# A change to a kernel

A Trainium2 kernel in raw Bass. Each change is traced through the code before it is run; then its result is given, and at the end why.

## The inputs

From the reference program:

~~~python
D_MODEL = 1024
BATCH = 1
SEQ = 256
DEPTH = 2
DEC_BATCH = 8
DEC_SEQ = 4
PAST_LEN = 2048
PAGE_SIZE = 128
GLA_HEADS = 4
GLA_DK = D_MODEL // 2
GLA_DV = D_MODEL
GLA_HDK = GLA_DK // GLA_HEADS
GLA_HDV = GLA_DV // GLA_HEADS
GLA_GATE_RANK = 16
GLA_TAU = 16.0
GLA_CHUNK = 64
GLA_SPLITS = [GLA_DK, 2 * GLA_DK, 2 * GLA_DK + GLA_DV, 2 * GLA_DK + 2 * GLA_DV]
GLA_IN = 2 * GLA_DK + 2 * GLA_DV + GLA_GATE_RANK
D_RNN = 1280
RG_BLOCKS = 8
RG_BLOCK = D_RNN // RG_BLOCKS
CONV_W = 4
RG_C = 8.0
PEER_HEADS = 8
PEER_NKEYS = 128
PEER_N = PEER_NKEYS * PEER_NKEYS
PEER_DQ = 256
PEER_DHALF = PEER_DQ // 2
PEER_TOPK = 16
PEER_TOKEN_BLOCK = 256
EPS = 1e-6
N_GLA = (DEPTH + 1) // 2
N_RG = DEPTH // 2
kernel_name = 'hybrid_gla_rglru_peer_step'
~~~

The reference program's inputs, by name, type and shape:

~~~text
x_prompt: float32 [1, 256, 1024]
x_sample: float32 [8, 4, 1024]
c_prompt: float32 [1, 1024]
c_sample: float32 [8, 1024]
state_gla: float32 [1, 8, 4, 128, 256]
state_rglru_h: float32 [1, 8, 1280]
state_rglru_conv: float32 [1, 8, 3, 1280]
ada_w: float32 [2, 1024, 6144]
ada_b: float32 [2, 6144]
norm_mix_g: float32 [2, 1024]
norm_ffn_g: float32 [2, 1024]
gla_w_in: float32 [1, 1024, 3088]
gla_w_gate2: float32 [1, 16, 512]
gla_b_gate: float32 [1, 512]
gla_onorm_g: float32 [1, 256]
gla_w_out: float32 [1, 1024, 1024]
rg_w_in: float32 [1, 1024, 2560]
rg_conv_w: float32 [1, 4, 1280]
rg_conv_b: float32 [1, 1280]
rg_w_a: float32 [1, 8, 160, 160]
rg_b_a: float32 [1, 1280]
rg_w_x: float32 [1, 8, 160, 160]
rg_b_x: float32 [1, 1280]
rg_lambda: float32 [1, 1280]
rg_w_out: float32 [1, 1280, 1024]
peer_w_q: float32 [2, 1024, 2048]
peer_sub_keys: float32 [2, 8, 2, 128, 128]
peer_u: float32 [2, 16384, 1024]
peer_v: float32 [2, 16384, 1024]
final_norm_g: float32 [1024]
~~~

## The kernel

This version passes the check below. Parts that the changes do not touch are left out, as marked.

~~~python
from contextlib import ExitStack
import concourse.bass as bass
from concourse import mybir
F32 = mybir.dt.float32
F32R = mybir.dt.float32r
U32 = mybir.dt.uint32
BF16 = mybir.dt.bfloat16
ALU = mybir.AluOpType
ACT = mybir.ActivationFunctionType
AX_X = mybir.AxisListType.X
P = 128
D = 1024
KD = D // P
SEQ = 256
NB, NT = 8, 4
T = SEQ + NB * NT
NSEQ = 1 + NB
EPS = 1e-6
HEADS, HDV = 4, 256
CH = 64
NCH = SEQ // CH
# ... lines 22 to 24 left out
RT = DR // P
PH, TOPK, NKEY = 8, 16, 128
SLOTS = PH * TOPK
GROUPS = SEQ // 2
LATE = GROUPS // 2
EARLY = NKEY - LATE
POOL_LOWS = 56
PICKS = PH // 4 * TOPK
GRING = 3
GUSES = [len(range(b, 2 * PICKS, GRING)) for b in range(GRING)]
def spread(first, step):
    at = {}
# ... lines 37 to 43 left out
RING = 4
# ... lines 45 to 67 left out
for _c in range(NKEY):
    U0_ITEMS.append(("u", _c))
    for _g, _b in enumerate(ADA_BODIES):
        if _c - _b in ADA_AT:
            U0_ITEMS.append(("ada", (ADA_FIRST + _g) * KD + ADA_AT.index(_c - _b)))
U0_AT = {item: at for at, item in enumerate(U0_ITEMS)}
MIX_ADA = {j: [] for j in range(24)}
for _a in range(24):
    MIX_ADA[_a // 4 * 3 + max(0, _a % 4 - 1)].append(16 + _a)
MIX_ITEMS = []
# ... lines 78 to 86 stand in the diff
MIX_MODS = {10: 2, 16: 3, 20: 4}
U_LOADS = (len(U0_ITEMS), NKEY)
STREAM, SPLIT, LOWS, BANKED, RAW = {}, {}, {}, {}, {}
_n = _m = _l = _u = _r = 0
for _name, _c, _kind in SEGMENTS:
    STREAM[_name], SPLIT[_name], LOWS[_name], BANKED[_name], RAW[_name] = _n, _m, _l, _u, _r
    _n += {"ada_a": 0, "gla_in": len(MIX_ITEMS), "rg_in": len(RG_ITEMS), "uv0": len(U0_ITEMS) + NKEY}.get(_name, _c)
    _m += _c if _kind == "split" else 0
    _l += (_c - POOL_LOWS if _name[:2] == "uv" else _c) if _kind == "split" else 0
    _u += 0 if _name[:3] == "ada" else {"uv0": EARLY, "uv1": EARLY, "gla_out": 0, "rg_out": 0}.get(_name, _c)
    _r += _c if _name[:3] == "ada" else 0
def u_load(lay, c):
    at = U0_AT["u", c] if lay == 0 else c
    return at % RING, (STREAM[f"uv{lay}"] // RING + at // RING + 1) * 16
def mix_load(kind, c):
    at = MIX_AT[kind, c]
    return at % RING, (STREAM["gla_in"] // RING + at // RING + 1) * 16
def rg_load(kind, c):
    at = RG_AT[kind, c]
    return at % RING, (STREAM["rg_in"] // RING + at // RING + 1) * 16
def ada_load(a):
    at = U0_AT["ada", a]
# ... lines 109 to 114 left out
def build_step(nc, xt, ct, par, con, ada, gla_in, w_lr, w_gate2, gla_out, wq, keys, u_tab, u_rows, v_tab, rg_in, gates,
               rg_out, rg_tail, gla_state, h_state, conv_state,
               y_out, gla_p_out, gla_s_out, h_out, conv_p_out, conv_s_out):
    with ExitStack() as ctx:
        def sb(name, shape, dt=F32):
            return ctx.enter_context(nc.sbuf_tensor(name, shape, dt))
        def sem(name):
            return ctx.enter_context(nc.semaphore(name))
        hid_hi = sb("hid_hi", [P, KD, T], F32R)
        hid_lo = sb("hid_lo", [P, KD, T], F32R)
        raw = sb("raw", [P, RING, D])
        w_hi = sb("w_hi", [P, 2, D], F32R)
        w_lo = sb("w_lo", [P, 2, D], F32R)
        oh_lo = sb("oh_lo", [P, 2, 2, NKEY], F32R)
        oh_eq = sb("oh_eq", [P, 2, 2, NKEY], BF16)
        sel_w = sb("sel_w", [P, 2, T], F32R)
        sel_i = sb("sel_i", [P, 2, T])
        mod = sb("mod", [P, 2, 6, KD, NSEQ])
        parm = sb("parm", [P, PAR_N])
        const = sb("const", [P, 2 * P])
# ... lines 135 to 141 stand in the diff
            n = 1
            for d in dims:
                n *= d
# ... lines 145 to 158 left out
        hid = area(32256, KD, T)
        mean, root, newt = area(31392, T), area(31680, T), area(31968, T)
# ... lines 161 to 190 left out
        yb = area(2880, RT, T)
# ... lines 192 to 195 left out
        mult = xb
# ... lines 197 to 200 left out
        sp = area(21056, 9, RT)
# ... lines 202 to 233 left out
        def pcol(name, a=0, b=None):
            lo, hi = PAR_COLS[name]
            return parm[:, lo + a:hi if b is None else lo + b]
# ... lines 237 to 240 left out
        pu = ctx.enter_context(nc.psum_tensor("pu", [P, 4, 512], F32))
        pm = ctx.enter_context(nc.psum_tensor("pm", [P, 4, 512], F32))
        raw_full = [sem(f"raw_full{s}") for s in range(RING)]
        first_in = [sem(f"first_in{n}") for n in range(KD)]
# ... lines 245 to 250 stand in the diff
        split_used = sem("split_used")
        raw_used = sem("raw_used")
        gate_used = sem("gate_used")
        pu_evac = sem("pu_evac")
# ... lines 255 to 260 left out
        smp_low = sem("smp_low")
# ... lines 262 to 280 left out
        swa_ready = sem("swa_ready")
        scaled_ready = sem("scaled_ready")
        mix_added = sem("mix_added")
        vec = sem("vec")
        act_own = sem("act_own")
        (consts_in, ones_set, cond_ready, side_in, sq_ready, sum_ready, mean_ready, root_ready, hid_ready, hh_ready,
         hl_ready) = [sem(n) for n in (
            "consts_in", "ones_set", "cond_ready", "side_in", "sq_ready", "sum_ready", "mean_ready", "root_ready",
            "hid_ready", "hh_ready", "hl_ready")]
        (lr_ready, lrt_ready, z_ready, absz_ready, minz_ready, log_ready, cum_ready, exps_ready, dend_ready,
         edend_ready, ke_ready, q_ready, qk_ready, tr_ready, tr_evac, sc_ready, sc_masked, qm_zero, qm_ready,
         kem_ready, os_ready, os_evac, o_ready, o_evac, ds_ready, s_new, st_in, st_used, stn_ready, st_out,
         omean_ready, oroot_ready, oinv_ready, osc_ready, otr_ready, og_ready, og_low, gla_p_done) = [sem(n) for n in (
# ... lines 294 to 298 left out
        (rg_side, conv_vec, conv_own, conv_ready, tanh_ready, exp_a_ready, sqrt_ready, sp_ready, gelu_y, lame_ready, hs_ready,
         gate_evac, gx_ready, h_ready, hg_pool, hg_ready) = [
            sem(n) for n in ("rg_side", "conv_vec", "conv_own", "conv_ready", "tanh_ready", "exp_a_ready", "sqrt_ready",
                             "sp_ready", "gelu_y", "lame_ready", "hs_ready", "gate_evac", "gx_ready", "h_ready", "hg_pool",
# ... lines 303 to 310 left out
        HIGH_BEFORE = {"gla_in": 0, "gla_out": KD + 1, "wq0": 2 * KD + 2, "rg_in": 3 * KD + 3, "rg_out": 4 * KD + 4,
# ... lines 312 to 319 left out
        NORM_OF = {0: "gla_in", 1: "wq0", 2: "rg_in", 3: "wq1"}
# ... lines 321 to 325 left out
        def freed(eng, name, c, first_half=False):
            if first_half:
                eng.wait_ge(lo_pool, c + (int(name[2]) * POOL_LOWS + 1))
            else:
                eng.wait_ge(lo_done, c + (LOWS[name] + 1 - (POOL_LOWS if name[:2] == "uv" else 0)))
# ... lines 331 to 350 left out
        def _(sp_):
# ... lines 352 to 354 left out
            for n, name in enumerate(order):
# ... lines 356 to 381 left out
                elif name[:2] == "uv":
# ... lines 383 to 393 left out
                    else:
                        with sp_.Fori(1, (POOL_LOWS + RING) // RING) as i:
                            for s in range(RING):
                                freed(sp_, name, i * RING - RING + s, first_half=True)
                                sp_.dma_start(raw[:, s, :], u_tab[lay, i * RING + s]).then_inc(raw_full[s], 16)
                        with sp_.Fori((POOL_LOWS + RING) // RING, NKEY // RING) as i:
                            for s in range(RING):
                                freed(sp_, name, i * RING - RING + s)
                                sp_.dma_start(raw[:, s, :], u_tab[lay, i * RING + s]).then_inc(raw_full[s], 16)
                    def v_load(first, last):
                        with sp_.Fori(first, last) as i:
                            for s in range(RING):
                                freed(sp_, name, i * RING + (NKEY - RING + s))
                                sp_.dma_start(raw[:, s, :], v_tab[lay, i * RING + s]).then_inc(raw_full[s], 16)
# ... lines 408 to 412 left out
                elif total > RING:
                    with sp_.Fori(1, total // RING) as i:
                        for s in range(RING):
                            freed(sp_, name, i * RING - RING + s)
                            sp_.dma_start(raw[:, s, :], srcs[name][i * RING + s]).then_inc(raw_full[s], 16)
            for two in range(KD // 2):
                sp_.wait_ge(out_ready, 2 * two + 2)
                sp_.dma_start(y_out[:, 2 * two:2 * two + 2, :], hid[:, 2 * two:2 * two + 2, :]).then_inc(y_done, 16)
            sp_.wait_ge(y_done, 16 * KD // 2)
        @block.gpsimd
        def _(pool):
            def norm_samples(n, lay, j_shift):
                h_s = hid[:, :, SEQ:T].rearrange("p k (b t) -> p k b t", b=NB)
                x_s = x[:, :, SEQ:T].rearrange("p k (b t) -> p k b t", b=NB)
                root_s = root[:, SEQ:T].rearrange("p (b t) -> p b t", b=NB).unsqueeze(1).to_broadcast([P, KD, NB, NT])
# ... lines 428 to 430 left out
                pool.wait_ge(sum_ready, n + 1)
# ... lines 432 to 434 left out
                pool.tensor_tensor(h_s, h_s, root_s, ALU.mult).then_inc(smp_own, 1)
                pool.wait_ge(smp_own, 2 * n + 2)
# ... lines 437 to 445 stand in the diff
                pool.wait_ge(smp_low, 2 + 2 * lay)
                pool.wait_ge(x_out, 16 * (lay + 1))
# ... lines 448 to 452 left out
                def early_low(i, s, slot):
                    pool.wait_ge(hi_done, i * RING + (m0 + s + 1))
                    pool.tensor_tensor(w_lo[:, s % 2, :], raw[:, slot, :], w_hi[:, s % 2, :].bitcast(F32),
                                       ALU.subtract).then_inc(lo_pool, 1)
# ... lines 457 to 463 left out
                def pick(n):
                    b, rows = n % GRING, n % PICKS
# ... lines 466 to 471 left out
                    pool.indirect_dma_start(picked[b], None, u_rows if n < PICKS else v_rows,
                                            bass.IndirectOffsetOnAxis(ap=pick_id[:, rows:rows + 1], axis=0)).then_inc(picked_in[b], 16)
# ... lines 474 to 480 left out
                pool.wait_ge(split_used, m0 + EARLY - 1)
# ... lines 482 to 490 left out
                firsts(0, True)
                with pool.Fori(1, GROUPS // 2) as i:
# ... lines 493 to 498 stand in the diff
                pool.dma_start(s_in[:, b, :], gla_state[b]).then_inc(st_in, 16)
            pool.wait_ge(exps_ready, 2)
# ... lines 501 to 523 left out
            pool.memset(ones, 1.0).then_inc(ones_set, 1)
# ... lines 525 to 534 left out
            pool.wait_ge(pu_evac, BANKED["rg_in"] + RT)
# ... lines 536 to 573 left out
        def _(act):
            own = [0]
            def link(ins):
                own[0] += 1
                ins.then_inc(act_own, 1)
                act.wait_ge(act_own, own[0])
# ... lines 580 to 588 left out
            def ada_half(g, half, acc):
# ... lines 590 to 593 left out
                act.activation(ada_row[:], acc[:, half * P:half * P + P], ACT.Copy).then_inc(ada_row_ready, 1)
            def ada_bias(g, turned):
                act.wait_ge(ada_tr, 2 * g + 2)
                for kk in range(KD):
                    at = kk % 2 * P + kk // 2 * 32
                    last = act.activation(mod[:, g // 6, g % 6, kk, :], turned[:, at:at + NSEQ], ACT.Identity,
                                          bias=pcol("ada_b", g * KD + kk, g * KD + kk + 1))
# ... lines 601 to 607 left out
            def high(s4, s2, full):
                act.wait_ge(raw_full[s4], full)
                act.activation(w_hi[:, s2, :], raw[:, s4, :], ACT.Copy).then_inc(hi_done, 1)
            def project(name, dest):
                total, m0, n0 = counts[name], SPLIT[name], STREAM[name]
                def group(i, first):
                    for s in range(2 if first else 0, 4):
                        act.wait_ge(split_used, i * 4 + (m0 + s - 1))
                        if not (first and s < 2):
                            act.activation(dest[:, i * 4 + (s - 2), :], pu[:, (s - 2) % 4, 0:T], ACT.Copy).then_inc(pu_evac, 1)
# ... lines 618 to 622 left out
                for s in range(2):
                    act.wait_ge(split_used, m0 + total - 1 + s)
                    act.activation(dest[:, total - 2 + s, :], pu[:, 2 + s, 0:T], ACT.Copy).then_inc(pu_evac, 1)
            def next_high(n, c):
                m, n0 = SPLIT[NORM_OF[n]], STREAM[NORM_OF[n]]
                if m + c >= 2:
                    act.wait_ge(split_used, m + c - 1)
                if n == 0:
                    slot, full = mix_load("w", c)
                    high(slot, c, full)
# ... lines 633 to 649 stand in the diff
                    act.activation(hid_hi[:, kk, 0:SEQ], hid[:, kk, 0:SEQ], ACT.Identity,
                                   bias=mod[:, lay, j_shift, kk, 0:1]).then_inc(hh_ready, 1)
            def out_ahead(name):
                for c in range(2):
                    act.wait_ge(split_used, SPLIT[name] + c - 1)
                    high(c, c, (STREAM[name] // RING + 1) * 16)
            def project_out(name, n):
                m0, n0 = SPLIT[name], STREAM[name]
                for c in range(2, KD):
                    act.wait_ge(split_used, m0 + c - 1)
# ... lines 660 to 666 left out
            def peer(lay):
# ... lines 668 to 673 left out
                for n in range(9):
                    act.wait_ge(s_ready, lay * 9 + n + 1)
                    act.activation(scor[n // 4][:, 4 * (n % 4):4 * (n % 4) + 4, :],
                                   pm[:, n % 4, :].rearrange("p (a n) -> p a n", a=4), ACT.Copy).then_inc(s_evac, 1)
# ... lines 678 to 682 left out
                m0, g0 = SPLIT[name], lay * GROUPS
                full0 = (STREAM[name] // RING + 1) * 16
                def gelu(tile, s):
                    act.activation(acts[:, bass.ds(tile, 1), :], pu[:, s % 4, 0:SEQ].unsqueeze(1),
                                   ACT.Gelu_apprx_tanh).then_inc(pu_evac, 1)
                def gelu_in_place(s):
                    act.activation(pu[:, s % 4, 0:SEQ], pu[:, s % 4, 0:SEQ], ACT.Gelu_apprx_tanh).then_inc(u_gelu, 1)
# ... lines 690 to 699 left out
                def u_early_ada(c):
                    act.wait_ge(split_used, m0 + c - 1)
                    slot, full = u_load(0, c)
# ... lines 703 to 706 left out
                def second_hot(i, s, first):
                    for r in range(2):
                        if not (first and s == 0):
                            act.wait_ge(oh_used, i * 8 + (g0 + 2 * s + r - 1))
                        for t in range(2):
                            last = act.activation(oh_b[:, r, t, :], iota, ACT.Abs, scale=-1.0,
                                                  bias=sel_i[:, 1, bass.ds(i * 16 + (4 * s + 2 * r + t), 1)])
                        last.then_inc(abs_done, 1)
                        act.wait_ge(abs_done, i * 8 + (g0 + 2 * s + r + 1))
                        act.activation(oh_b[:, r], oh_b[:, r].bitcast(F32), ACT.Relu, bias=1.0,
                                       scale=-1.0).then_inc(ob_act, 1)
# ... lines 718 to 729 left out
                def u_late_ada(n):
# ... lines 731 to 737 left out
                    slot, full = u_load(0, c)
# ... lines 739 to 762 left out
                def sample_step(c):
# ... lines 764 to 767 left out
                    if c == SGELU_AT:
                        act.wait_ge(dot_done, (lay + 1) * PICKS)
                        act.activation(pick_g, pick_u, ACT.Gelu_apprx_tanh).then_inc(sgelu_ready, 1)
                    for n in MIX_SCALE_AT.get(c, ()):
# ... lines 772 to 774 left out
                        act.activation(src if n else mix_acc, src, ACT.Identity,
                                       scale=pick_wa[:, n:n + 1]).then_inc(scaled_ready, 1)
# ... lines 777 to 791 left out
                    with act.Fori(1, LATE // 4) as i:
                        u_late(i, False)
# ... lines 794 to 800 stand in the diff
                for half in range(2):
                    act.wait_ge(v_bank, lay * 3 + 2 * half + 1)
                    act.activation(v_tok_out[:, 2 * half, :], pm[:, 2 * half, :], ACT.Copy).then_inc(v_evac_act, 1)
# ... lines 804 to 806 left out
            act.wait_ge(consts_in, 32)
            root_table()
            ada_half(0, 0, pu[:, ADA_BANK[0], :])
            norm_root(0)
            ada_half(0, 1, pu[:, ADA_BANK[0], :])
# ... lines 812 to 817 left out
            def evac(n):
                act.wait_ge(tr_ready, n + 1)
                kind, c, bank = TR[n]
                rows, width = 64, 256 if kind == "kes" else 512
                dst = {"v0": lambda: v_tok[:, c, 0:512], "v1": lambda: v_tok[:, c, 512:1024], "ke": lambda: ke_tok[:, c, :],
                       "vs": lambda: v_s, "kes": lambda: ke_s}[kind]()
                act.activation(dst, pm[0:rows, bank, 0:width], ACT.Copy).then_inc(tr_evac, 1)
            def o_copy(c):
                act.wait_ge(o_ready, c + 1)
                act.activation(o_sq[c], pm[:, O_BANK[c], :], ACT.Square)
                act.activation(o_tok[c], pm[:, O_BANK[c], :], ACT.Copy).then_inc(o_evac, 1)
            def gate_step(j):
                if j == 5:
                    act.wait_ge(lr_ready, 1)
                    act.activation(lr_t, pm[0:RANK, 0, 0:T], ACT.Copy).then_inc(lrt_ready, 1)
# ... lines 833 to 840 left out
                if j == 8:
                    act.activation(e_neg, e_neg, ACT.Ln, bias=1.0).then_inc(log_ready, 1)
# ... lines 843 to 853 left out
            for j in range(24):
                if j >= 2:
                    out_tile(j - 2)
                    ring_at, full = mix_load("w", j)
# ... lines 858 to 866 left out
                if j == 20:
# ... lines 868 to 871 left out
                    act.activation(o_s, pu[:, 3, 0:HDV], ACT.Copy).then_inc(os_evac, 1)
# ... lines 873 to 875 left out
                if j == 22:
# ... lines 877 to 879 left out
                    act.activation(o_root, o_mean, ACT.Abs_reciprocal_sqrt).then_inc(oroot_ready, 1)
                    act.wait_ge(oinv_ready, 1)
                    for n in range(2 * NCH + 1):
                        part = o_s if n == 2 * NCH else o_tok[n // 2][:, n % 2 * HDV:n % 2 * HDV + HDV]
                        act.activation(part, part, ACT.Identity, scale=o_root[:, n:n + 1]).then_inc(osc_ready, 1)
            m_out = SPLIT["gla_out"]
            out_tile(22)
            act.wait_ge(split_used, m_out - 1)
            high(0, 0, (STREAM["gla_out"] // RING + 1) * 16)
            out_tile(23)
            act.wait_ge(split_used, m_out)
            for kk in range(KD):
                if kk == 3:
                    act.wait_ge(og_ready, KD + 2)
                    act.activation(hid_hi[:, :, SEQ:T], gt[:, :, SEQ:T], ACT.Copy).then_inc(hh_ready, 1)
                act.wait_ge(og_ready, OG_AT[kk] + 1)
                act.activation(hid_hi[:, kk, 0:SEQ], gt[:, kk, 0:SEQ], ACT.Copy).then_inc(hh_ready, 1)
# ... lines 897 to 907 left out
            act.wait_ge(mod_ready, 12)
            norm_high(2, 1, 0)
# ... lines 910 to 916 stand in the diff
                high(at, c % 2, full)
            def sigmoids(gate, dst, bias):
                for o in range(RT):
                    act.wait_ge(gate_used, gate * RT + o + 1)
                    act.activation(dst[:, o, :], pm[:, (gate * RT + o) % 4, 0:T], ACT.Sigmoid,
                                   bias=pcol(bias, o, o + 1)).then_inc(gate_evac, 1)
            def tanhs(first, last):
                for o in range(first, last):
                    act.activation(mult[:, o, :], g_r[:, o, :], ACT.Tanh, scale=sp[:, 7, o:o + 1]).then_inc(tanh_ready, 1)
            for c in range(2, 15):
                rg_step(c)
# ... lines 928 to 952 stand in the diff
            for kk in range(KD):
                if kk == 2:
# ... lines 955 to 959 left out
                act.activation(hid_hi[:, kk, :], yb[:, kk, :], ACT.Copy).then_inc(hh_ready, 1)
# ... lines 961 to 969 left out
        def _(pe):
# ... lines 971 to 980 left out
            def square_sum(n, kk):
                pe.wait_ge(sq_ready, n * KD + kk + 1)
                last = mm(pm[:, 0, 0:T], ones, hid[:, kk, :], start=(kk == 0), stop=(kk == KD - 1))
                if kk == KD - 1:
                    last.then_inc(sum_ready, 1)
            def ada_chunk(a, slot, full, acc):
                kk = a % KD
                pe.wait_ge(raw_full[slot], full)
# ... lines 989 to 1041 left out
            def peer(lay):
# ... lines 1043 to 1066 left out
                m0, n0, u0, l0, g0 = SPLIT[name], lay * NKEY, BANKED[name], LOWS[name], lay * GROUPS
# ... lines 1068 to 1183 left out
            def turns(n):
# ... lines 1185 to 1194 left out
                else:
                    for h in range(HEADS):
                        rows = slice(h // 2 * 32, h // 2 * 32 + 32)
# ... lines 1198 to 1238 left out
            def gla_piece(j):
# ... lines 1240 to 1263 left out
                if j == 15:
# ... lines 1265 to 1270 left out
                    for h in range(HEADS):
                        rows = slice(h // 2 * 32, h // 2 * 32 + 32)
# ... lines 1273 to 1373 left out
            def rg_gate(gate):
                pe.wait_ge(conv_ready, 1)
                for c in range(4 * gate, 4 * gate + 4):
                    sg, part = c // 2 % 2, c % 2
                    slot, full = rg_load("g", c)
# ... lines 1379 to 1396 left out
            for o in range(KD):
# ... lines 1398 to 1410 left out
                last.then_inc(split_used, 1)
# ... lines 1412 to 1416 left out
            pe.wait_ge(ones_set, 3)
# ... lines 1418 to 1420 left out
        def _(dve):
            own = [0]
            tt_, ts, stt = dve.tensor_tensor, dve.tensor_scalar, dve.scalar_tensor_tensor
            def link(ins):
                own[0] += 1
                ins.then_inc(vec, 1)
                dve.wait_ge(vec, own[0])
# ... lines 1428 to 1433 left out
            def low(m, s4, s2, l2=None):
                dve.wait_ge(hi_done, m + 1)
                tt_(w_lo[:, s2 if l2 is None else l2, :], raw[:, s4, :], w_hi[:, s2, :].bitcast(F32), ALU.subtract).then_inc(lo_done, 1)
# ... lines 1437 to 1443 left out
            def next_low(n, c):
                low(SPLIT[NORM_OF[n]] + c, mix_load("w", c)[0] if n == 0 else c, c)
            def moving_low(src, name):
                dve.wait_ge(hh_ready, HIGH_BEFORE[name] + 1)
                tt_(hid_lo[:], src, hid_hi[:].bitcast(F32), ALU.subtract).then_inc(hl_ready, 1)
            def norm_inverse(n):
                dve.wait_ge(sum_ready, n + 1)
                ts(mean, pm[:, 0, 0:T], 1.0 / D, EPS, ALU.mult, ALU.add).then_inc(mean_ready, 1)
                dve.wait_ge(mean_ready, n + 1)
                dve.wait_ge(root_ready, n + 1)
                link(tt_(newt, root, root, ALU.mult))
                link(stt(newt, newt, -0.5, mean, ALU.mult, ALU.mult))
                stt(root, newt, 1.5, root, ALU.add, ALU.mult).then_inc(inv_ready, 1)
                dve.wait_ge(inv_ready, n + 1)
            def norm_coef(n, gain, lay, j_shift):
                stt(coef[:], mod[:, lay, j_shift + 1], 1.0, bc(gain, P, KD, NSEQ), ALU.add,
                    ALU.mult).then_inc(coef_ready, 1)
                dve.wait_ge(coef_ready, n + 1)
            def norm_apply(n, lay, j_shift):
                name, shift = NORM_OF[n], lambda kk: mod[:, lay, j_shift, kk, 0:1]
# ... lines 1464 to 1476 stand in the diff
                    next_low(0, 0)
                for kk in range(KD - 2 if n else 0, KD):
# ... lines 1479 to 1481 left out
            def inverse_root(r, m, t):
                link(tt_(t, r, r, ALU.mult))
                link(stt(t, t, -0.5, m, ALU.mult, ALU.mult))
                link(stt(r, t, 1.5, r, ALU.add, ALU.mult))
            def residual(kk, mixed, x_in, lay, j_gate):
                stt(x[:, kk, 0:SEQ], mixed[:, 0:SEQ], mod[:, lay, j_gate, kk, 0:1], x_in[:, kk, 0:SEQ], ALU.mult, ALU.add)
                part = newt[:, kk * 32:kk * 32 + 32]
                link(tt_(part.rearrange("p (b t) -> p b t", b=NB), mixed[:, SEQ:T].rearrange("p (b t) -> p b t", b=NB),
                         bc(mod[:, lay, j_gate, kk, 1:NSEQ], P, NB, NT), ALU.mult))
                tt_(x[:, kk, SEQ:T], x_in[:, kk, SEQ:T], part, ALU.add).then_inc(x_ready, 1)
# ... lines 1492 to 1498 left out
            def out_rows(name, n, lay, j_gate):
                m0 = SPLIT[name]
                for c in range(2, KD):
# ... lines 1502 to 1504 left out
                    dve.wait_ge(split_used, m0 + c - 1)
                    residual(c - 2, pu[:, (c - 2) % 4, 0:T], x, lay, j_gate)
                for c in (KD - 2, KD - 1):
                    dve.wait_ge(split_used, m0 + c + 1)
                    residual(c, pu[:, c % 4, 0:T], x, lay, j_gate)
                    next_low(n, c - KD + 2)
            def top16(values, n, width, out, out_i):
                for part in range(2):
# ... lines 1513 to 1518 left out
                    if part == 0:
# ... lines 1520 to 1522 left out
            def mods(first, last):
                for g in range(first, last):
                    dve.wait_ge(ada_tr, 2 * g + 2)
                    by_half = "p (part half) b -> p part half b"
                    turned = pu[:, ADA_BANK[g], 2 * P:4 * P].rearrange("p (half part b) -> p part half b", half=2, part=4)
                    j = 1 - g if g < 2 else g
# ... lines 1529 to 1548 stand in the diff
                dve.wait_ge(s_evac, lay * 9 + (4, 8, 9)[tt])
                top16(scor[tt], 2 * heads_n, NKEY, val, idx)
                dve.tensor_copy(idx_f[:, 0:2 * heads_n], idx[:, 0:2 * heads_n])
# ... lines 1552 to 1560 left out
                tt_(by_head, best[:, 0:heads_n], best[:, 0:heads_n, 0:1].to_broadcast([P, heads_n, TOPK]),
                    ALU.subtract).then_inc(shift_ready, 1)
# ... lines 1563 to 1583 left out
            def peer(lay):
# ... lines 1585 to 1591 left out
                m0, n0, u0, g0, l0 = SPLIT[name], lay * NKEY, BANKED[name], lay * GROUPS, lay * LATE
# ... lines 1593 to 1664 left out
                dve.wait_ge(split_used, m0 + EARLY - 1)
# ... lines 1666 to 1677 left out
                low(m0 + NKEY, 0, 0)
                weight_low(0, n0, 0)
                dve.wait_ge(w_made, g0 + GROUPS)
                dve.wait_ge(u_gelu, l0 + LATE)
                product(NKEY - 1, 3)
# ... lines 1683 to 1690 stand in the diff
                dve.wait_ge(s_mix, lay + 1)
                by_seq = "p k (b t) -> p k b t"
                part = area(33792, KD, NB * NT)
                link(tt_(part.rearrange(by_seq, b=NB), pu[:, 3, 0:256].rearrange("p (k b t) -> p k b t", k=KD, b=NB),
                         bc(mod[:, lay, 5, :, 1:NSEQ], P, KD, NB, NT), ALU.mult))
                tt_(x[:, :, SEQ:T], x2[:, :, SEQ:T], part, ALU.add).then_inc(xs_ready, 1)
                for half in range(2):
                    if half == 0:
                        dve.wait_ge(v_bank, lay * 3 + 2)
                    else:
                        dve.wait_ge(split_used, m0 + 2 * NKEY)
# ... lines 1702 to 1706 left out
            dve.wait_ge(consts_in, 32)
# ... lines 1708 to 1714 left out
            def state_chunk(c):
# ... lines 1716 to 1719 left out
                for h in range(HEADS):
# ... lines 1721 to 1723 left out
                    else:
                        stt(s_pr[:, h, :], s_pr[:, h, :], e_pos[:, h, end:end + 1], add, ALU.mult, ALU.add).then_inc(s_new, 1)
# ... lines 1726 to 1731 left out
            def gla_step(j):
# ... lines 1733 to 1771 left out
                if j == 17:
# ... lines 1773 to 1776 left out
                    for p in range(2):
                        rows = slice(p * 32, p * 32 + 32)
# ... lines 1779 to 1818 left out
            for e in range(2):
                turned = pm[:, 0, e * P:e * P + P].rearrange("p (h t) -> p h t", h=HEADS)
                tile = gt.rearrange("p (h e) t -> p h e t", e=2)[:, :, e, SEQ:T]
                stt(tile, turned, pcol("onorm_g", e, e + 1), tile, ALU.mult, ALU.mult).then_inc(og_ready, 1)
            hh0 = HIGH_BEFORE["gla_out"]
            for kk in range(KD):
                if kk == 1:
                    dve.wait_ge(hh_ready, hh0 + 4)
                    tt_(hid_lo[:, :, SEQ:T], gt[:, :, SEQ:T], hid_hi[:, :, SEQ:T].bitcast(F32), ALU.subtract).then_inc(og_low, 1)
                dve.wait_ge(hh_ready, hh0 + kk + (1 if kk < 3 else 2))
                tt_(hid_lo[:, kk, 0:SEQ], gt[:, kk, 0:SEQ], hid_hi[:, kk, 0:SEQ].bitcast(F32), ALU.subtract).then_inc(hl_ready, 1)
# ... lines 1830 to 1838 left out
            m0, cw = SPLIT["rg_in"], pcol("conv_w")
            def conv_tile(o):
                dve.wait_ge(pu_evac, BANKED["rg_in"] + o + 1)
                link(ts(xc[:, o, :], xb[:, o, :], cw[:, 3 * RT + o:3 * RT + o + 1], pcol("conv_b", o, o + 1),
                        ALU.mult, ALU.add))
                for tap in range(3):
                    back = 3 - tap
                    link(stt(xc[:, o, back:SEQ], xb[:, o, 0:SEQ - back], cw[:, tap * RT + o:tap * RT + o + 1],
                             xc[:, o, back:SEQ], ALU.mult, ALU.add))
            def rg_low(c):
                low(m0 + c, rg_load("w", c)[0], c % 2)
            for c in range(2, 15):
                rg_low(c)
                if 3 <= c < 3 + RT:
# ... lines 1853 to 1860 stand in the diff
                dve.wait_ge(exp_a_ready, HALF * half + HALF)
                dve.wait_ge(sqrt_ready, half + 1)
                link(stt(m, a, 1.0, m, ALU.add, ALU.mult))
                dve.memset(a[:, :, 0:1], 0.0)
                link(dve.memset(m[:, :, 0:1], 1.0))
                dve.wait_ge(gx_ready, HALF * half + HALF)
                link(tt_(m, m, xi, ALU.mult))
                a0, b0, h_in = samples(a)[:, :, :, 0], samples(m)[:, :, :, 0], h0[:, tiles, :]
                link(tt_(h_in, a0, h_in, ALU.mult))
                link(tt_(b0, b0, h_in, ALU.add))
                link(dve.memset(a0, 0.0))
# ... lines 1872 to 1896 stand in the diff
            dve.tensor_copy(hl_out[:, :, 0:1], g_r[:, :, SEQ - 1:SEQ])
            dve.tensor_copy(hl_out[:, :, 1:NSEQ], samples(g_r)[:, :, :, NT - 1]).then_inc(hs_ready, 1)
# ... lines 1899 to 1901 left out
            for kk in range(KD):
                stt(hid[:, kk, :], x[:, kk, :], pcol("final_g", kk, kk + 1), root, ALU.mult, ALU.mult).then_inc(out_ready, 1)
_PARAMS = ["xt", "ct", "par", "con", "ada", "gla_in", "w_lr", "w_gate2", "gla_out", "wq", "keys", "u_tab", "u_rows", "v_tab",
           "rg_in", "gates", "rg_out", "rg_tail", "gla_state", "h_state", "conv_state"]
_OUTS = [("y", (P, KD, T)), ("gla_p", (P, HEADS, HDV)), ("gla_s", (NB, P, D)), ("h", (P, RT, NSEQ)),
# ... lines 1907 to 1913 left out
        kk, n = a.shape[0] // P, a.shape[1] // P
# ... lines 1915 to 1983 left out
~~~

## The check

Each version is built for the chip and then run in the instruction-level simulator with its race detector on. The run must end, and the outputs must be finite and agree with the reference within bounds. A version can fail by a data race, a semaphore race, a deadlock, NaN or inf, wrong values, a read of memory that it has not written, or a refusal by the build. The simulator fills memory that was never written with NaN and refuses most reads of bytes that still belong to an earlier tile.

## Change 1, to the kernel above

~~~diff
--- before.py
+++ after.py
@@ -78,9 +78,10 @@
 for _c in range(24):
     MIX_ITEMS += [("w", _c)] + [("ada", _a) for _a in MIX_ADA[_c]]
 MIX_AT = {item: at for at, item in enumerate(MIX_ITEMS)}
-RG_PLAN = [("w", _c) for _c in range(13)] + [("g", 0)] + [("w", _c) for _c in range(13, 18)] + [("g", 1), ("w", 18), ("w", 19)]
-RG_ITEMS = ([("w", _c) for _c in range(15)] + [("g", _c) for _c in range(4)] + [("w", _c) for _c in range(15, 20)]
-            + [("g", _c) for _c in range(4, 8)])
+RG_PLAN = [("w", _c) for _c in range(13)] + [("g", 0)] + [("w", _c) for _c in range(13, 17)] + [("g", 1)]
+RG_PLAN += [("w", _c) for _c in range(17, 20)]
+RG_ITEMS = ([("w", _c) for _c in range(15)] + [("g", _c) for _c in range(4)] + [("w", _c) for _c in range(15, 19)]
+            + [("g", _c) for _c in range(4, 8)] + [("w", 19)])
 RG_AT = {item: at for at, item in enumerate(RG_ITEMS)}
 ADA_BANK = (0, 1, 2, 3, 2)
 MIX_ROW = {7: (2, 0), 9: (2, 1), 13: (3, 0), 15: (3, 1), 18: (4, 0), 19: (4, 1)}
@@ -135,7 +136,7 @@
         cond = sb("cond", [P, KD, NSEQ])
         coef = sb("coef", [P, KD, NSEQ])
         ada_row = sb("ada_row", [P, P])
-        warm = sb("warm", [P, 1])
+        eps = sb("eps", [P, 1])
         arena = sb("arena", [P, NKEY * T])
         x_keep = nc.dram_tensor("x_keep", [P, KD, T], F32).ap()
         def area(at, *dims, dt=F32, parts=P):
@@ -245,6 +246,7 @@
         cond_in = sem("cond_in")
         const_in = sem("const_in")
         x_in = sem("x_in")
+        eps_set = sem("eps_set")
         hid_full = sem("hid_full")
         hi_done = sem("hi_done")
         lo_done = sem("lo_done")
@@ -437,9 +439,10 @@
                 if n == 0:
                     pool.wait_ge(mod_ready, 2)
                 pool.tensor_tensor(h_s, h_s, shift_s, ALU.add).then_inc(smp_ready, 1)
-                pool.wait_ge(hh_ready, HIGH_BEFORE[NORM_OF[n]] + 3)
-                pool.tensor_tensor(hid_lo[:, :, SEQ:T], hid[:, :, SEQ:T], hid_hi[:, :, SEQ:T].bitcast(F32),
-                                   ALU.subtract).then_inc(smp_low, 1)
+                if n == 0:
+                    pool.wait_ge(hh_ready, HIGH_BEFORE[NORM_OF[n]] + 3)
+                    pool.tensor_tensor(hid_lo[:, :, SEQ:T], hid[:, :, SEQ:T], hid_hi[:, :, SEQ:T].bitcast(F32),
+                                       ALU.subtract).then_inc(smp_low, 1)
             def peer_pool(lay):
                 m0, g0 = SPLIT[f"uv{lay}"], lay * GROUPS
                 pool.wait_ge(hl_ready, LOW_BEFORE[f"wq{lay}"] + KD)
@@ -493,6 +496,7 @@
                     firsts(i, False)
                 for n in range(GRING, 2 * PICKS):
                     pick(n)
+            pool.memset(eps[:], EPS).then_inc(eps_set, 1)
             pool.memset(ones, 1.0).then_inc(ones_set, 1)
             norm_samples(0, 0, 0)
             for b in range(NB):
@@ -633,17 +637,20 @@
                 else:
                     high(c, c, (n0 // RING + 1) * 16)
             def root_table():
-                act.activation(warm[:], pcol("final_g", 0, 1), ACT.Abs_reciprocal_sqrt)
+                act.activation(newt[:, 0:1], pcol("final_g", 0, 1), ACT.Abs_reciprocal_sqrt)
             def norm_root(n):
-                act.wait_ge(mean_ready, n + 1)
-                act.activation(root, mean, ACT.Abs_reciprocal_sqrt).then_inc(root_ready, 1)
+                if n == 0:
+                    act.wait_ge(eps_set, 1)
+                act.wait_ge(sum_ready, n + 1)
+                act.activation(root, pm[:, 0, 0:T], ACT.Abs_reciprocal_sqrt, scale=1.0 / D,
+                               bias=eps[:, 0:1]).then_inc(root_ready, 1)
             def square(n, kk):
                 if n:
                     act.wait_ge(x_ready, (n - 1) * KD + kk + 1)
                 act.activation(hid[:, kk, :], x[:, kk, :], ACT.Square).then_inc(sq_ready, 1)
             def norm_high(n, lay, j_shift):
                 for kk in range(KD):
-                    if kk == 2:
+                    if kk == (1 if n else 2):
                         act.wait_ge(smp_ready, n + 1)
                         act.activation(hid_hi[:, :, SEQ:T], hid[:, :, SEQ:T], ACT.Copy).then_inc(hh_ready, 1)
                     act.wait_ge(hid_ready, n * KD + kk + 1)
@@ -794,7 +801,7 @@
                 for c in range(NKEY):
                     v_step(c)
                     sample_step(c)
-                    if lay == 0 and c == 121:
+                    if lay == 0 and c == 119:
                         act.activation(sp[:, 1, :], pcol("lam"), ACT.Abs).then_inc(lame_ready, 1)
                         act.wait_ge(lame_ready, 1)
                         act.activation(sp[:, 1, :], sp[:, 1, :], ACT.Exp, scale=-1.0).then_inc(lame_ready, 1)
@@ -910,7 +917,7 @@
             rows, m_rg = area(0, 2 * RT, T), SPLIT["rg_in"]
             def rg_evac(c):
                 act.wait_ge(split_used, m_rg + c + 1)
-                act.activation(rows[:, c, :], pu[:, c % 4, 0:T], ACT.Copy if c < 18 else ACT.Gelu_apprx_tanh).then_inc(pu_evac, 1)
+                act.activation(rows[:, c, :], pu[:, c % 4, 0:T], ACT.Copy if c < 17 else ACT.Gelu_apprx_tanh).then_inc(pu_evac, 1)
             def rg_step(c):
                 rg_evac(c - 2)
                 at, full = rg_load("w", c)
@@ -928,25 +935,24 @@
             sigmoids(0, g_r, "b_a")
             act.wait_ge(sp_ready, 1)
             act.wait_ge(gate_evac, RT)
-            tanhs(0, 5)
-            rg_step(15)
-            tanhs(5, 8)
-            rg_step(16)
-            tanhs(8, RT)
-            rg_step(17)
+            tanhs(0, RT)
+            rg_evac(13)
             for o in range(RT):
                 act.activation(av[:, o, :], g_r[:, o, :], ACT.Exp, scale=sp[:, 8, o:o + 1]).then_inc(exp_a_ready, 1)
-            rg_step(18)
             act.wait_ge(tanh_ready, RT)
             for half in range(2):
                 tiles = slice(half * HALF, half * HALF + HALF)
                 act.activation(mult[:, tiles, :], mult[:, tiles, :], ACT.Sqrt).then_inc(sqrt_ready, 1)
-            rg_step(19)
+            rg_evac(14)
+            rg_evac(15)
             sigmoids(1, g_i, "b_x")
-            act.wait_ge(pu_evac, BANKED["rg_in"] + 18)
-            act.activation(yb[:, 0:8, :], yb[:, 0:8, :], ACT.Gelu_apprx_tanh).then_inc(gelu_y, 1)
+            rg_evac(16)
+            act.wait_ge(pu_evac, BANKED["rg_in"] + 17)
+            act.activation(yb[:, 0:7, :], yb[:, 0:7, :], ACT.Gelu_apprx_tanh).then_inc(gelu_y, 1)
+            rg_evac(17)
             rg_evac(18)
             full_out = (STREAM["rg_out"] // RING + 1) * 16
+            act.wait_ge(lo_done, LOWS["rg_in"] + 20)
             high(0, 0, full_out)
             rg_evac(19)
             act.wait_ge(split_used, SPLIT["rg_out"])
@@ -1464,13 +1470,17 @@
                 def scaled(kk):
                     return stt(hid[:, kk, 0:SEQ], x[:, kk, 0:SEQ], coef[:, kk, 0:1], root[:, 0:SEQ], ALU.mult, ALU.mult)
                 def low_part(kk):
-                    dve.wait_ge(hh_ready, HIGH_BEFORE[name] + kk + (1 if kk < 2 else 2))
+                    dve.wait_ge(hh_ready, HIGH_BEFORE[name] + kk + (1 if kk < (1 if n else 2) else 2))
                     stt(hid_lo[:, kk, 0:SEQ], hid[:, kk, 0:SEQ], shift(kk), hid_hi[:, kk, 0:SEQ].bitcast(F32),
                         ALU.add, ALU.subtract).then_inc(hl_ready, 1)
                 for kk in range(KD):
                     scaled(kk).then_inc(hid_ready, 1)
                     if n and kk >= 2:
                         low_part(kk - 2)
+                    if n and kk == 2:
+                        dve.wait_ge(hh_ready, HIGH_BEFORE[name] + 2)
+                        tt_(hid_lo[:, :, SEQ:T], hid[:, :, SEQ:T], hid_hi[:, :, SEQ:T].bitcast(F32),
+                            ALU.subtract).then_inc(smp_low, 1)
                 if n == 0:
                     mods(1, 2)
                     dve.wait_ge(mod_ready, 2)
@@ -1529,20 +1539,29 @@
                     tt_(mod[:, j // 6, j % 6].rearrange(by_half, half=2), turned[:, :, :, 0:NSEQ],
                         bc(pcol("ada_b", j * KD, j * KD + KD), P, KD, NSEQ).rearrange(by_half, half=2),
                         ALU.add).then_inc(mod_ready, 1)
-            def decay_scale():
-                dve.wait_ge(lame_ready, 2)
-                link(ts(sp[:, 2, :], sp[:, 1, :], 2.0, None, ALU.add))
-                link(dve.reciprocal(sp[:, 2, :], sp[:, 2, :]))
-                link(tt_(sp[:, 3, :], sp[:, 1, :], sp[:, 2, :], ALU.mult))
-                link(tt_(sp[:, 4, :], sp[:, 3, :], sp[:, 3, :], ALU.mult))
-                link(ts(sp[:, 5, :], sp[:, 4, :], 1.0 / 17, 1.0 / 15, ALU.mult, ALU.add))
-                for odd in (13, 11, 9, 7, 5, 3, 1):
+            def decay_terms(*odds):
+                for odd in odds:
                     link(tt_(sp[:, 5, :], sp[:, 5, :], sp[:, 4, :], ALU.mult))
                     link(ts(sp[:, 5, :], sp[:, 5, :], 1.0 / odd, None, ALU.add))
-                link(tt_(sp[:, 5, :], sp[:, 5, :], sp[:, 3, :], ALU.mult))
-                link(ts(sp[:, 6, :], pcol("lam"), -4.0, 0.0, ALU.mult, ALU.max))
-                link(stt(sp[:, 7, :], sp[:, 5, :], 8.0, sp[:, 6, :], ALU.mult, ALU.add))
-                ts(sp[:, 8, :], sp[:, 7, :], -2.0, None, ALU.mult).then_inc(sp_ready, 1)
+            def decay_scale(part):
+                if part == 0:
+                    dve.wait_ge(lame_ready, 2)
+                    link(ts(sp[:, 2, :], sp[:, 1, :], 2.0, None, ALU.add))
+                    link(dve.reciprocal(sp[:, 2, :], sp[:, 2, :]))
+                    link(tt_(sp[:, 3, :], sp[:, 1, :], sp[:, 2, :], ALU.mult))
+                    link(tt_(sp[:, 4, :], sp[:, 3, :], sp[:, 3, :], ALU.mult))
+                if part == 1:
+                    link(ts(sp[:, 5, :], sp[:, 4, :], 1.0 / 17, 1.0 / 15, ALU.mult, ALU.add))
+                    decay_terms(13, 11)
+                if part == 2:
+                    decay_terms(9, 7, 5)
+                if part == 3:
+                    decay_terms(3, 1)
+                    link(tt_(sp[:, 5, :], sp[:, 5, :], sp[:, 3, :], ALU.mult))
+                if part == 4:
+                    link(ts(sp[:, 6, :], pcol("lam"), -4.0, 0.0, ALU.mult, ALU.max))
+                    link(stt(sp[:, 7, :], sp[:, 5, :], 8.0, sp[:, 6, :], ALU.mult, ALU.add))
+                    ts(sp[:, 8, :], sp[:, 7, :], -2.0, None, ALU.mult).then_inc(sp_ready, 1)
             def route(lay, tt):
                 heads_n = PH if tt < 2 else 2
                 slots_n = heads_n * TOPK
@@ -1683,8 +1702,8 @@
                 for c in range(NKEY):
                     v_step(c)
                     sample_step(c)
-                    if lay == 0 and c == 122:
-                        decay_scale()
+                    if lay == 0 and 121 <= c < 126:
+                        decay_scale(c - 121)
                 dve.wait_ge(x_back, 16 * (lay + 1))
                 if lay == 0:
                     dve.wait_ge(mod_ready, 12)
@@ -1853,8 +1872,6 @@
                     conv_tile(c - 3)
                 if c == 2 + RT:
                     dve.engine_nop().then_inc(conv_vec, 1)
-            for c in range(15, 20):
-                rg_low(c)
             def recur(half):
                 tiles = slice(half * HALF, half * HALF + HALF)
                 a, m, xi, h = av[:, tiles, :], mult[:, tiles, :], g_i[:, tiles, :], g_r[:, tiles, :]
@@ -1872,25 +1889,32 @@
                 flat = "p a t -> p (a t)"
                 dve.tensor_tensor_scan(h.rearrange(flat), a.rearrange(flat), m.rearrange(flat), 0.0, ALU.mult,
                                        ALU.add).then_inc(h_ready, 1)
-            recur(0)
+            for c in range(15, 20):
+                at, full = rg_load("w", c)
+                dve.wait_ge(raw_full[at], full)
+                dve.wait_ge(split_used, m0 + c - 1)
+                dve.tensor_copy(w_hi[:, c % 2, :], raw[:, at, :]).then_inc(hi_done, 1)
+                rg_low(c)
+                if c == 18:
+                    recur(0)
             recur(1)
             low(SPLIT["rg_out"], 0, 0)
             dve.wait_ge(h_ready, 2)
             dve.wait_ge(gelu_y, 1)
             def times_h(o):
-                if o >= 8:
+                if o >= 7:
                     dve.wait_ge(pu_evac, BANKED["rg_in"] + RT + o + 1)
                 tt_(yb[:, o, :], yb[:, o, :], g_r[:, o, :], ALU.mult).then_inc(hg_ready, 1)
             def turned_low(kk):
                 dve.wait_ge(hh_ready, HIGH_BEFORE["rg_out"] + kk + 1)
                 tt_(hid_lo[:, kk, :], yb[:, kk, :], hid_hi[:, kk, :].bitcast(F32), ALU.subtract).then_inc(hl_ready, 1)
-            times_h(5)
             for kk in range(3):
                 turned_low(kk)
-                if kk < 2:
-                    times_h(6 + kk)
+                times_h(5 + kk)
+            for kk in range(3, 6):
+                turned_low(kk)
             low(SPLIT["rg_out"] + 1, 1, 1)
-            for kk in range(3, KD):
+            for kk in range(6, KD):
                 turned_low(kk)
             for o in (8, 9):
                 times_h(o)
~~~

### Trace

1. Hunks in order.
 - `RG_PLAN`, `RG_ITEMS`: ring order of the rg_in weights and gate chunks.
 - `warm` becomes `eps` [P,1]; new semaphore `eps_set`.
 - Pool: `hid_lo` sample subtraction only for n==0; memset of `eps`.
 - ACT: `root_table` writes `newt[:, 0:1]`; `norm_root` reads `pm[:, 0, 0:T]`; `norm_high` puts samples at kk==1 for n>0; the `lam` work moves from c 121 to 119.
 - ACT rg part: Gelu split at 17, `rg_step(15..19)` replaced by evacs, a `lo_done` wait added.
 - DVE: sample low part in `norm_apply`, `decay_scale` in five parts, highs of w15..w19, `recur(0)` at c==18, tail reordered.

2. Ring order. Items: w0..w14 at 0..14, g0..g3 at 15..18, w15..w18 at 19..22, g4..g7 at 23..26, w19 at 27. Slots are `at % RING`. g4 (slot 3) replaces w15, g5 (slot 0) w16, g6 (slot 1) w17, g7 (slot 2) w18, w19 (slot 3) g4. Does gate 1 wait for a weight that waits for gate 1? w18's high needs `split_used >= m0 + 17`, so w16, which `RG_PLAN` puts before g1. `rg_low(18)` frees slot 2 for g7 before `recur(0)`. w19 needs g4 consumed and w17 done, both reachable. No cycle there.

3. The load loop for rg_in, and the first four rg_out loads, which now replace g5, g6, g7, w19 instead of four gate chunks, stand in left-out lines. They cannot be judged; printed helpers index by item.

4. DVE highs. First trip c=15: `raw_full[3]` at its `full`, `split_used >= m0+14` (w13 done, the last PE user of `w_hi[:, 1]`), copy, `hi_done`, then `low` waits `hi_done >= m0+16`. Middle c=17: `m0+16`, w15 done. Last c=19: `m0+18`, w17 done. The RAW on `w_hi` is closed by `dve.wait_ge(hi_done, m + 1)`. The `w_lo` slot is free by the same `split_used` wait. A VectorE copy from SBUF fp32 to the F32R tile is legal in kind: DVE already writes F32R tiles such as `hid_lo`.

5. Can two engines make `hi_done` ambiguous? ACT's last rg_in increment is c=14; DVE's `rg_low(14)` waits for it before c=15. ACT's next is `high(0, 0, full_out)`, behind `act.wait_ge(lo_done, LOWS["rg_in"] + 20)`, which follows DVE's increment for c=19. The increments are totally ordered.

6. Deadlock walk. After c=14 ACT has evacuated tiles 0..12, so PE may write w15 (bank 3, freed by 11) and w16 (bank 0, freed by 12). ACT does tanhs, evac 13, exps, sqrt, evacs 14 and 15, then `sigmoids(1)`. None requires w19 or `recur`. DVE does 15..18, then `recur(0)` waits exp 5, sqrt 1, gx 5; gate 1 has its four chunks since low 18 is done. w17, w18, w19 use banks 1, 2, 3, freed by evacs 13, 14, 15. ACT evacs 16, 17, 18, then waits low 19, which follows `recur(0)`. The chain ends.

7. Gelu coverage. `rows` 10..16 are copied, and `wait_ge(pu_evac, BANKED["rg_in"] + 17)` covers tiles 0..16 before Gelu on `yb[:, 0:7]`. Tiles 17..19 get Gelu in evac. `times_h(7)` waits RT+8 = 18, which is tile 17. Each row gets Gelu once.

8. Tail. `turned_low(0..2)` depend on rows 0..2; products 5, 6, 7 are issued between them, and `turned_low(5)`, `(6)` and `(7)` come after their products. The `hg_ready` sequence stays 5, 6, 7, 8, 9. The ACT block at kk==2 is left out.

9. Sample low part. For n>0 the `hh_ready` order is kk0, samples, kk1. `low_part(0)` waits +1, the sample subtraction +2, `low_part(1)` +3, `low_part(7)` +9. These agree with ACT. ACT at kk=1 needs `smp_ready`, whose printed part does not depend on DVE's later low parts. `smp_low` still totals 2 and 4 at `2 + 2 * lay`; the pool increment for n=0 precedes the whole GLA stage, which precedes DVE's for n=1. PE's own waits on `hh_ready` are left out.

10. `eps`: pool writes it, increments `eps_set`, and ACT waits at n==0; later norms follow in ACT's program. The bias is a [P,1] SBUF operand and ScalarE may read PSUM. The value 1/sqrt(pm/D + EPS) is the old one.

11. `norm_root` no longer waits `mean_ready`. Does `root` get overwritten early? `sum_ready` n+1 follows PE squares, ACT squares, `x_ready`, and so DVE's use of the former `root`. PE's next use of `pm` bank 0 follows normalised data, which DVE makes only after `root_ready`. Ordered.

12. New overlap: ACT and DVE (`ts(mean, pm[:, 0, 0:T], ...)`) both go on `sum_ready` and read one bank × quadrants. The Trainium skill's PSUM page counts read against read among collisions on silicon. There is no write and no byte hazard; whether the simulator's detector models read-read collision is not printed. This stays an open risk rather than a shown failure.

13. `root_table` on `newt[:, 0:1]`: the printed call precedes `norm_root(0)`, whose `root_ready` gates DVE's `newt` write; ScalarE's queue is strict FIFO. Could a later call meet `part = newt[:, kk * 32:...]` in `residual`? Other call sites, if any, are left out.

14. `decay_scale`: parts 0..4 at c 121..125; coefficients run 17, 15, 13, 11, 9, 7, 5, 3, 1 as before, with `sp[:, 6]` independent, and `sp_ready` once. `lame_ready` reaches 2 at ACT's c=119, before DVE's 121. `sp` occupies 21056..21146, the same place written only two steps earlier.

15. Weighing: counts, ring and semaphores close on the printed lines. The riskiest new access is the shared read of `pm` bank 0; its reuse by PE is closed by `dve.wait_ge(root_ready, n + 1)`, while the concurrent reads are closed by nothing printed. Should it fail, a bank conflict or a race at the rg_out head comes first. The forecast is a pass.

Verdict before the run: it passes the check (chance of passing: 68 in 100).

### Result

The version failed with a data race.

~~~text
PsumBankConflict: PSUM bank conflict (core 0): Activation READ(pm) and the earlier DVE READ(pm) both use PSUM bank 4, partitions 0-31, and nothing orders them: the earlier instruction is DVE instruction #1 and engine Activation is only synchronized with DVE instructions through #0.
Prior Instruction I-15060 : DVE TensorScalarPtr wait:S[sum_ready]>=1 out=[dt.float32@arena_set+31392:[[36864, 128], [1, 288]]] in=[dt.float32@pm_set:[[2048, 128], [1, 288]], 0.0009765625, 0.000001] op0=AluOpType.mult reverse0=False op1=AluOpType.add reverse1=False apply_transpose=False is_tensor_scalar_addr=False is_scalar_tensor_tensor=False is_tensor_tensor_scan=False negate_second_output=False  update:S[mean_ready]++1
Current Instruction I-2029 : ACT Activation wait:S[sum_ready]>=1 out=[dt.float32@arena_set+31680:[[36864, 128], [1, 288]]] in=[dt.float32@pm_set:[[2048, 128], [1, 288]], dt.float32@eps_set:[[1, 128], [1, 1]], 0.0009765625, 0] func=ActivationFunctionType.Abs_reciprocal_sqrt  update:S[root_ready]++1
~~~

## Trying a fix

Step 12 found this overlap and left it open: DVE instruction #1, the `ts(mean, pm[:, 0, 0:T], ...)`, and ACT's `norm_root` both wait for `sum_ready` >= 1 and read PSUM bank 4, which is `pm` bank 0. DVE must read after `root_ready`; ACT then still needs no `mean_ready`.

~~~diff
--- before.py
+++ after.py
@@ -1455,7 +1455,7 @@
             def norm_inverse(n):
                 dve.wait_ge(sum_ready, n + 1)
+                dve.wait_ge(root_ready, n + 1)
                 ts(mean, pm[:, 0, 0:T], 1.0 / D, EPS, ALU.mult, ALU.add).then_inc(mean_ready, 1)
                 dve.wait_ge(mean_ready, n + 1)
-                dve.wait_ge(root_ready, n + 1)
                 link(tt_(newt, root, root, ALU.mult))
                 link(stt(newt, newt, -0.5, mean, ALU.mult, ALU.mult))
~~~

ACT increments `root_ready` when its read of `pm` is complete, so DVE's read now follows it in every norm. ACT waits for nothing that DVE makes after `sum_ready`, so no cycle appears, and all counts stay. `mean_ready` now covers both readers, which also serves any left-out wait of PE on it. The remaining risks are faults that this early stop hid: left-out calls of `root_table` writing `newt[:, 0:1]`, and the rg_out load order. Chance of passing: 77 in 100.

The patched version failed with a data race.

~~~text
RaceCondition: Single-core race (core 0)
WRITE(arena) without proper synchronization with prior op WRITE(arena) which is Activation instruction #143, but this WRITE is only synchronized with Activation instructions through #142.
Prior Instruction I-2266 : ACT Activation out=[dt.float32@arena_set+31968:[[36864, 128], [1, 1]]] in=[dt.float32@parm_set+128:[[222, 128], [1, 1]], 0, 1, 0] func=ActivationFunctionType.Abs_reciprocal_sqrt 
Current Instruction I-15339 : DVE TensorTensor out=[dt.float32@arena_set+31968:[[36864, 128], [1, 32]]] in=[dt.float32@pu_set+256:[[2048, 128], [1, 32]], dt.float32@mod_set+145:[[864, 128], [1, 8], [0, 4]]] op=AluOpType.mult  update:S[vec]++1
~~~

### A second try, on top of the first

The bank conflict no longer shows; the new message is a fault it hid, which step 13 asked about. The prior writer is ACT instruction #143, an `Abs_reciprocal_sqrt` of one `parm` column into arena+31968. That is the form of `root_table`, and 31968 is the start of `newt`. The current writer is DVE's `tt_(part...)` in `residual` at kk=0, 32 columns from 31968, synchronized with ACT only through #142. Change 1 replaced the private `warm` by `newt[:, 0:1]`; likely a left-out call of `root_table` runs beside `residual`. The throwaway result needs an order against the other engines' accesses to its cell, or a cell that no other engine touches. A second column of `eps` supplies it for 4 bytes per partition and without a wait. Pool's `memset` must then cover only column 0, or it would race with the first `root_table`.

~~~diff
--- before.py
+++ after.py
@@ -137,5 +137,5 @@
         coef = sb("coef", [P, KD, NSEQ])
         ada_row = sb("ada_row", [P, P])
-        eps = sb("eps", [P, 1])
+        eps = sb("eps", [P, 2])
         arena = sb("arena", [P, NKEY * T])
         x_keep = nc.dram_tensor("x_keep", [P, KD, T], F32).ap()
@@ -497,5 +497,5 @@
                 for n in range(GRING, 2 * PICKS):
                     pick(n)
-            pool.memset(eps[:], EPS).then_inc(eps_set, 1)
+            pool.memset(eps[:, 0:1], EPS).then_inc(eps_set, 1)
             pool.memset(ones, 1.0).then_inc(ones_set, 1)
             norm_samples(0, 0, 0)
@@ -638,5 +638,5 @@
                     high(c, c, (n0 // RING + 1) * 16)
             def root_table():
-                act.activation(newt[:, 0:1], pcol("final_g", 0, 1), ACT.Abs_reciprocal_sqrt)
+                act.activation(eps[:, 1:2], pcol("final_g", 0, 1), ACT.Abs_reciprocal_sqrt)
             def norm_root(n):
                 if n == 0:
~~~

Only ACT writes column 1 of `eps`, nothing reads it, and the bias still reads column 0, so every call of `root_table` is free of `newt`. Semaphore counts stay. `eps` grows by 4 bytes per partition, and the printed tensors come close to the usable size, so a refusal by the build is possible but unlikely. A further hidden fault in the reordered rg part, above all the left-out load order at the head of rg_out, weighs more. Chance of passing: 76 in 100.

The patched version passed the check.

The run confirms the check's pass for both patches together; the patched version was not run on a chip. They cure both faults: DVE's read of `pm` follows `root_ready`, and `eps[:, 1:2]` is ACT's alone. Given up is the overlap of DVE's `ts(mean, ...)` with ACT's root. "DVE must read after `root_ready`" is too strong, since ACT waiting for `mean_ready` would also order the reads. The later call of `root_table` was a guess at left-out lines.

## Why change 1 failed

Two reads of one PSUM bank in the same quadrant by different engines conflict when nothing orders them; the check's first message reports this case, with the bank and the partitions. Before the change, ACT read `mean` in SBUF behind `mean_ready`, so DVE alone of the two read the bank.

The second fault has its own rule. A result that nobody reads is still a write, and it races with any unordered read or write of the same bytes by another engine. `warm` had protected `root_table`, because the tensor held nothing else.

A chip would be exposed to the first fault too: the Trainium skill's PSUM page reports that a ScalarE read and a VectorE read overlapping on one bank and quadrant raise `PSUM_COLLISION` and return mostly wrong data.

The trace in hindsight. Step 12 found the exact pair and then set it aside, because the accesses are two reads and the detector's model was not printed. Step 15 conceded that "the concurrent reads are closed by nothing printed" and still forecast a pass.

The unchecked assumption was that read against read might be harmless to the check. The Trainium skill's PSUM page counts the pair as a collision on 20 of 20 executes, so "no byte hazard" in step 12 understates it: the hazard goes by bank and quadrant, not by bytes.

Step 13 asked the right question about the second fault, a later call of `root_table` against `part` in `residual`, and left it open. Step 15 did not weigh it. The printed first call was ordered by `root_ready`, but that said nothing of later calls, and the change had taken away the one tensor that made every call safe.

To carry over. When a change lets a second engine read a PSUM bank directly, look for a semaphore that orders its read against the other engine's accesses: two reads of one bank and quadrant that are released by the same semaphore and ordered by nothing else conflict. When it moves a throwaway write into a shared buffer, check every call against that buffer's other users.
